# A change to a kernel

A Trainium2 kernel in raw Bass. Each change is traced through the code before it is run; then its result is given, and at the end why.

## The inputs

From the reference program:

~~~python
D_MODEL = 1024
BATCH = 1
SEQ = 256
DEPTH = 2
N_A_LAYERS = DEPTH // 2
N_B_LAYERS = DEPTH - N_A_LAYERS
CONV_WIDTH = 3
FFN_HIDDEN = -(-8 * D_MODEL // (3 * 256)) * 256
N_HEADS = 16
N_KV_GROUPS = 4
HEADS_PER_GROUP = N_HEADS // N_KV_GROUPS
HEAD_DIM = 64
L_CMP = 32
D_CMP = 16
L_SLC = 64
N_SEL = 16
WINDOW = 512
CMP_HIDDEN = 256
Q_BLOCK = 64
N_KV_SETS = 6
RMS_EPS = 1e-5
NEG_INF = -1e30
FORCE_BONUS = 1e4
DEPTH_2 = 1
ATTN_WIDTH = D_MODEL // 2
ATTN_HEAD_DIM = 64
N_ATTN_HEADS = ATTN_WIDTH // ATTN_HEAD_DIM
MLSTM_WIDTH = D_MODEL - ATTN_WIDTH
N_MLSTM_HEADS = 4
MLSTM_HEAD_DIM = MLSTM_WIDTH // N_MLSTM_HEADS
MLSTM_CHUNK = 64
CONV_WIDTH_2 = 4
DILATED_PATTERNS = ((128, 1), (512, 4), (2048, 16))
ATTN_BLOCK = 128
ATTN_SCALE = ATTN_HEAD_DIM ** -0.5
D_FF = ((8 * D_MODEL // 3 + 255) // 256) * 256
N_MOD = 6
RMS_EPS_2 = 1e-6
IN_COLS = sum(IN_SPLITS)
_drawn_inputs = setup_inputs
def setup_inputs(seed=0):
    out = dict(first_inputs(seed))
    for name, value in second_inputs(seed + 1).items():
        if name != "x":
            out[name + "_2"] = value
    return out
def setup_inputs(seed=0):
    import zlib
    import numpy as np
    out = dict(_drawn_inputs(seed))
    spreads = {}
    factors = {'kv_norm': 7.14,
     'cmp_pe_k': 8.0,
     'cmp_pe_v': 8.0,
     'b_norm': 8.0,
     'f_norm': 2.959,
     'g_mix_2': 4.337,
     'b_conv_2': 64.0,
     'b_igate_2': 200.0,
     'q_norm_g_2': 8.0,
     'k_norm_g_2': 8.0,
     'mlstm_norm_g_2': 19.65,
     'g_ffn_2': 4.078}
    for name, (base, spread) in spreads.items():
        noise = np.random.default_rng([zlib.crc32(name.encode()), seed]).standard_normal(out[name].shape)
        drawn = base * np.exp(spread * noise) if base else spread * noise
        out[name] = __import__('jax').numpy.asarray(drawn.astype(out[name].dtype))
    for name, factor in factors.items():
        out[name] = (out[name] * factor).astype(out[name].dtype)
    return out
~~~

## The kernel

This version passes the check below. Parts that the changes do not touch are left out, as marked.

~~~python
from contextlib import ExitStack
import concourse.bass as bass
from concourse import mybir
F32 = mybir.dt.float32
F32R = mybir.dt.float32r
ALU = mybir.AluOpType
ACT = mybir.ActivationFunctionType
AX_X = mybir.AxisListType.X
P = 128
T = 256
TT = T // P
D = 1024
KT = D // P
FFN = 2816
FT = FFN // P
# ... lines 16 to 40 left out
FFNS = (F0, F1, F2)
# ... lines 42 to 46 left out
def plan_chunks():
# ... lines 48 to 62 left out
    steps(F1, FT, True)
    steps(MX, 14, False)
    steps(MO, 4, False)
    steps(F2, FT, True)
    return chunks, chunk_of
CHUNKS, CHUNK_OF = plan_chunks()
def layer_kernel(nc, t, out, last_stage=7):
    ctx = ExitStack()
    def sb(name, shape, dt=F32, on=ctx):
        return on.enter_context(nc.sbuf_tensor(name, shape, dt))
    def sem(name):
        return ctx.enter_context(nc.semaphore(name))
    g_raw = sb("g_raw", [P, 2, KT, 512])
# ... lines 76 to 83 stand in the diff
    over_y.close()
    ybuf = sb("ybuf", [P, KT, T])
    gu = sb("gu", [P, 2, 2, T])
    hid_hi = sb("hid_hi", [P, 2, T], F32R)
    hid_lo = sb("hid_lo", [P, 2, T], F32R)
    rstd = sb("rstd", [P, T])
# ... lines 90 to 136 left out
    xin_hi = sb("xin_hi", [P, KT, T + 2], F32R, on=over)
    xin_lo = sb("xin_lo", [P, KT, T + 2], F32R, on=over)
# ... lines 139 to 147 left out
    qk_m = sb("qk_m", [P, KT, T], on=over)
    v_m = sb("v_m", [P, TT, 512], on=over)
    og_s = sb("og_s", [P, NM, T], on=over)
    a_col = sb("a_col", [P, TT, NM], on=over)
# ... lines 152 to 159 stand in the diff
    over_b.close()
    over_b = ExitStack()
    sb("pad_b", [P, 4096], on=over_b)
    k_dup = sb("k_dup", [P, 2, NG, T], on=over_b)
    v_tok = sb("v_tok", [P, 2, TT, T], on=over_b)
# ... lines 165 to 167 left out
    e_odd = sb("e_odd", [P, 2, 768], on=over_b)
    c_tmp = sb("c_tmp", [P, 2 * T], on=over_b)
    sb("pad_x", [P, 2 * NG * 288 - 2 * 768 - 2 * T], on=over_b)
# ... lines 171 to 181 left out
    over_b = ExitStack()
# ... lines 183 to 197 left out
    ps = ctx.enter_context(nc.psum_tensor("ps", [P, 8, 512], F32))
# ... lines 199 to 203 left out
    ada_loaded = [sem("ada_loaded0"), sem("ada_loaded1")]
# ... lines 205 to 207 left out
    g_hi_made, g_lo_made = sem("g_hi_made"), sem("g_lo_made")
    d_hi_made, d_lo_made = sem("d_hi_made"), sem("d_lo_made")
    side_hi, side_lo = sem("side_hi"), sem("side_lo")
    g_done, g_evac = sem("g_done"), sem("g_evac")
    d_done, tail_done = sem("d_done"), sem("tail_done")
    opa_hi_made, opa_made = sem("opa_hi_made"), sem("opa_made")
    opb_hi_made, opb_made = sem("opb_hi_made"), sem("opb_made")
    ahead_hi_made, ahead_lo_made = sem("ahead_hi_made"), sem("ahead_lo_made")
    xin_hi_made, xin_made = sem("xin_hi_made"), sem("xin_made")
    csil_made = sem("csil_made")
    ada_turned = sem("ada_turned")
    fold_made, cmp_tok_copied, cmp_turned = sem("fold_made"), sem("cmp_tok_copied"), sem("cmp_turned")
    ada_added, ada_summed, mod_made = sem("ada_added"), sem("ada_summed"), sem("mod_made")
    res_added = sem("res_added")
    sq_made, ss_done, rms_made = sem("sq_made"), sem("ss_done"), sem("rms_made")
# ... lines 223 to 228 stand in the diff
    kv_copied = sem("kv_copied")
    b_cmp_made, cmp_hid_done, cmp_hid_silu = sem("b_cmp_made"), sem("cmp_hid_done"), sem("cmp_hid_silu")
    kc_done, kc_made = sem("kc_done"), sem("kc_made")
    gate_done, gate_exp, gate_turned, gates_copied = (sem("gate_done"), sem("gate_exp"), sem("gate_turned"),
# ... lines 233 to 255 left out
    def pair(bank, n=T):
        return ps[:, bank, 0:2 * n].rearrange("p (a n) -> p a n", a=2)
    def evacs(g):
        return g + 1 - FT * sum(g >= f + FT for f in FFNS) - max(0, min(MO - MX_ACT, g + 1 - MX_ACT))
    def gbank(g):
        return 6 if g in (QG + 2, QG + 3, WO) else 4 + g % 4
# ... lines 262 to 282 left out
    gate_row = gu[0:48, 0, 0, :]
    vrep = gu[:, 1, :, :]
    mod_rows = (e_odd[:, 1, :], gu[:, :, :, :].rearrange("p a b t -> p (a b t)")[:, 0:768])
# ... lines 286 to 291 left out
    blk16 = small[:, 0:8]
    def c_max(q):
        return small[:, 16 + 16 * q:32 + 16 * q]
    def shift_cols(slot):
# ... lines 296 to 301 stand in the diff
    def norm_index(n):
        return n if n < 5 else n - 1
    def e_of(h):
        return (e_even if h // 2 % 2 else e_odd)[:, h % 2, :]
# ... lines 306 to 309 left out
    A_FILL = {"n0": 0, "n1": 1, "n2": 2, "attn": 3, "n5": 4, "mix": 5, "n6": 6}
    B_FILL = {"b": 4, "n3": 12}
    def piece_ready(eng, n, j):
        if n == 0:
            eng.wait_ge(x_loaded[j], 16)
        elif n in (1, 3, 6):
            eng.wait_ge(g_evac, evacs({1: AO, 3: WO, 6: MO}[n] + j))
# ... lines 317 to 321 left out
    def released(eng, c):
# ... lines 323 to 327 left out
        else:
            eng.wait_ge(g_hi_made, g + 2)
            eng.wait_ge(g_lo_made, g + 2)
# ... lines 331 to 334 left out
        for first, n, w in ((BG, 4, t["a_w_in"][0]), (AO, 4, t["a_w_out"][0]), (KV, 6, t["w_kv"]),
                            (QG, 4, t["b_w_qg"][0]), (WO, 4, t["b_w_o"][0]),
                            (MX, 14, t["w_in_2"][0]), (MO, 4, t["w_out_2"][0])):
# ... lines 338 to 351 left out
    def _(sp):
# ... lines 353 to 381 left out
        def load_ffn(f):
            c0, g0, d0, dc0 = CHUNK_OF[FFNS[f]], FFNS[f], FT * f, FT // 2 * f
            for c in range(3):
                load_g(c0 + c)
                if c == 0 and f > 0:
                    sp.wait_ge(g_done, (WO if f == 1 else MO) + 1)
                if dc0 + c >= 2:
                    sp.wait_ge(d_hi_made, 2 * (dc0 + c - 1))
                    sp.wait_ge(d_lo_made, 2 * (dc0 + c - 1))
                load_d(f, c, (dc0 + c) % 2)
            wa, wb = ffn_weights(f)
            with sp.Fori(0, 4) as i:
                for r in range(2):
                    sp.wait_ge(g_hi_made, i * 4 + (g0 + 4 + 2 * r))
                    sp.wait_ge(g_lo_made, i * 4 + (g0 + 4 + 2 * r))
                    load_pair((c0 + 3 + r) % 2, wa, wb, i * 512 + 256 * (3 + r), i * 512 + 256 * (3 + r))
                    sp.wait_ge(d_hi_made, i * 4 + (d0 + 4 + 2 * r))
                    sp.wait_ge(d_lo_made, i * 4 + (d0 + 4 + 2 * r))
# ... lines 400 to 443 left out
    def _(pool):
# ... lines 445 to 469 left out
        for a, lo, w in ((1, 0, 256), (0, 256, 128)):
# ... lines 471 to 493 left out
        for lo, w in ((0, 256), (256, 128)):
# ... lines 495 to 503 left out
        pool.tensor_tensor(fold, ident[:, 0:64], ident[:, 64:128], ALU.add).then_inc(fold_made, 1)
# ... lines 505 to 538 left out
    def _(act):
        def split_g(g):
# ... lines 541 to 544 left out
            if g >= 2:
                act.wait_ge(g_done, g - 1)
            paired = CHUNKS[c][0] == "pair"
            act.activation(part_view(g_hi, g, paired), raw_step(g), ACT.Copy).then_inc(g_hi_made, 1)
        def split_ahead(g, buf):
            c = CHUNK_OF[g]
            act.wait_ge(g_loaded[c % 2], 32 * (c // 2 + 1))
            act.activation(buf[:, :, :], raw_step(g)[:, 0:4, :], ACT.Copy).then_inc(ahead_hi_made, 1)
        def split_rest(g):
            paired = CHUNKS[CHUNK_OF[g]][0] == "pair"
            act.wait_ge(g_done, g - 1)
            act.activation(part_view(g_hi, g, paired)[:, 4:8], raw_step(g)[:, 4:8], ACT.Copy).then_inc(g_hi_made, 1)
        def gained_hi(n, j, buf, signal, gain, first=0):
            piece_ready(act, n, j)
            for k in (2 * j, 2 * j + 1):
                act.activation(buf[:, k, :], xres[:, k, :], ACT.Identity, scale=par_col(gain, first + k)).then_inc(signal, 1)
# ... lines 561 to 563 left out
        def root(n):
            act.wait_ge(ss_done, n + 1)
            e = 1 if n == 6 else 0
            act.activation(rstd[:, :], ps[:, 0, 0:T], ACT.Sqrt, scale=1.0 / D, bias=eps[:, e:e + 1]).then_inc(rms_made, 1)
        def product_and_gained(first, n, buf, signal, gain, gain_first):
            for s in range(4):
                if s < 3:
                    act.wait_ge(g_done, first + s + 1)
# ... lines 572 to 578 left out
        def hi_of_y(fills):
            for buf, signal, y0, bias in fills:
                for k in range(KT):
                    act.wait_ge(y_made, y0 + k + 1)
                    if bias is None:
                        act.activation(buf[:, k, :], ybuf[:, k, :], ACT.Copy).then_inc(signal, 1)
                    else:
                        act.activation(buf[:, k, :], ybuf[:, k, :], ACT.Identity, bias=mod_col(bias + k)).then_inc(signal, 1)
        def split_d(dslot, slot, loaded, free, j):
            act.wait_ge(d_loaded[slot], loaded)
            if free is not None:
                act.wait_ge(d_done, free)
            act.activation(d_hi[:, dslot, :], d_raw[:, slot, j, :], ACT.Copy).then_inc(d_hi_made, 1)
        def ffn(f):
            g0, d0, c0, dc0 = FFNS[f], FT * f, CHUNK_OF[FFNS[f]], FT // 2 * f
# ... lines 594 to 599 stand in the diff
                else:
                    act.activation(g, g, ACT.Silu, bias=shift_cols(r % 2)[:, 0:1]).then_inc(silu_made, 1)
                if not tail and not ahead:
                    c = c0 + (r + 2) // 2
                    act.wait_ge(g_loaded[c % 2], i * 32 + 32 * (c // 2 + 1))
                    act.wait_ge(g_done, s4 + (g0 + r + 1))
                    act.activation(part_view(g_hi, g0 + r, True), raw_cols(c % 2, r % 2, True),
                                   ACT.Copy).then_inc(g_hi_made, 1)
                act.wait_ge(hid_made, s4 + (d0 + r + 1))
                if not first or d0 + r >= 2:
                    act.wait_ge(d_done, s4 + (d0 + r - 1))
                act.activation(hid_hi[:, r % 2, :], gu[:, r % 2, 1, :], ACT.Copy).then_inc(hid_hi_made, 1)
                c = dc0 + r // 2
                if not ahead or f == 2:
                    free = None if first and d0 + r < 2 else s4 + (d0 + r - 1)
                    split_d(r % 2, c % 2, i * 16 + 16 * (c // 2 + 1), free, r % 2)
                if tail:
                    split_g(g0 + 20 + r + 2)
            split_g(g0 + 2)
            if f < 2:
                for r in range(2):
                    c = dc0 + r // 2
                    split_d(r % 2, c % 2, 16 * (c // 2 + 1), None if d0 + r < 2 else d0 + r - 1, r % 2)
            root((1, 3, 6)[f])
            if f == 2:
                act.activation(small[:, 12:14], eps[:, 0:2], ACT.Silu)
            split_g(g0 + 3)
            for r in range(4):
                step(0, r, first=True, ahead=r < 2)
            with act.Fori(1, 5) as i:
                for r in range(4):
                    step(i, r)
            for r in range(2):
                step(5, r, tail=True)
# ... lines 634 to 639 left out
        for q in range(4):
# ... lines 641 to 643 left out
            for s in range(2):
                act.activation(part_view(g_hi, s, True)[:, ks], raw_step(s)[:, ks],
                               ACT.Copy).then_inc(first_hi if q < 3 else g_hi_made, 1)
        for j in range(4):
            squares(0, j)
        for h in range(2):
            ks = slice(4 * h, 4 * h + 4)
            act.wait_ge(second_loaded[h], 32)
            if h == 0:
                act.wait_ge(g_done, CV + 1)
            act.activation(part_view(g_hi, 2, True)[:, ks], raw_step(2)[:, ks],
                           ACT.Copy).then_inc(g_hi_made if h else first_hi, 1)
        split_g(CV + 3)
        root(0)
        for i in range(8):
            act.wait_ge(g_done, CV + i + 1)
            if i >= 2:
                act.wait_ge(g_evac, i - 1)
            act.activation(gu[:, i % 2, 0, :], ps[:, gbank(CV + i), 0:T], ACT.Copy).then_inc(c_copied, 1)
            if i in SPLIT_BEHIND_COPY:
                split_g(CV + SPLIT_BEHIND_COPY[i])
        act.activation(csil[:, :], par_col("c_2", 0, 8), ACT.Silu).then_inc(csil_made, 1)
        act.wait_ge(side_loaded, 64)
        act.activation(qg_hi[:, :, :], qg_raw[:, :, :], ACT.Copy).then_inc(side_hi, 1)
        act.activation(if_hi[:, :, 0:NM], if_raw[:, :, 0:NM], ACT.Copy)
        act.activation(if_hi[:, :, 32:36], if_raw[:, :, NM:2 * NM], ACT.Copy).then_inc(side_hi, 1)
        for s in range(4):
            split_g(BG + s + 2)
            act.wait_ge(g_evac, BG + s + 1)
            act.activation(opb_hi[:, 2 * s:2 * s + 2, :], ybuf[:, 2 * s:2 * s + 2, :], ACT.Copy).then_inc(opb_hi_made, 1)
# ... lines 674 to 676 left out
        if last_stage >= 3:
# ... lines 678 to 686 left out
            def pad_copies(s):
                act.wait_ge(g_evac, evacs(KV + s))
# ... lines 689 to 692 left out
                act.activation(x[HD:P, :, 0, 0:T - 1], tiles[0:HD, :, 1:T], ACT.Copy).then_inc(kv_copied, 1)
            def key_copies(s):
                act.wait_ge(g_evac, evacs(KV + s))
# ... lines 696 to 698 left out
                act.activation(k[HD:P, :, 0, :], tiles[0:HD], ACT.Copy).then_inc(kv_copied, 1)
# ... lines 700 to 705 left out
            def tokens_copy(w):
                act.wait_ge(cmp_hid_done, w + 1)
                act.activation(hid_tok(w), ps[:, w, 0:256], ACT.Copy).then_inc(cmp_tok_copied, 1)
# ... lines 709 to 711 left out
            act.activation(hid_cmp[:, 0, :, :, :].rearrange("p a g n -> p (a g n)"), ps[:, 0, 256:384],
                           ACT.Silu).then_inc(cmp_hid_silu, 1)
# ... lines 714 to 718 left out
            for a in range(2):
                src = ps[:, 1, 256 + a * 64:256 + (a + 1) * 64].rearrange("p (g n) -> p g n", g=NG)
                act.activation(vrep[:, a, :].rearrange("p (g h n) -> p g h n", g=NG, h=4),
                               src.unsqueeze(2).to_broadcast([P, NG, 4, 16]), ACT.Silu).then_inc(cmp_hid_silu, 1)
# ... lines 723 to 771 left out
        if last_stage >= 5:
# ... lines 773 to 791 left out
            def tap_conv(s):
                act.wait_ge(act_evac, s - 3)
                for a in range(2):
                    i = 2 * ((s - 5) // 2) + a
                    act.activation(qk_m[:, i, :], zpad[:, a, 1:T + 1], ACT.Identity, scale=par_col("w_conv_2", i),
                                   bias=par_col("b_conv_2", i)).then_inc(conv_tapped, 1)
# ... lines 798 to 805 left out
            def head_log(s):
                b = MX_COLS[s]
                act.wait_ge(qk_ss, s + 1)
                act.activation(ybuf[:, 2 * b:2 * b + 2, :], pair(s % 2), ACT.Ln, scale=1.0 / HD,
                               bias=eps[:, 1:2]).then_inc(qk_root, 1)
# ... lines 811 to 832 left out
            def decay_exps(heads):
                act.wait_ge(a_made, 1)
                for m in heads:
                    act.wait_ge(arg_made, m + 1)
                    act.activation(decay[:, m, 0:256], decay[:, m, 0:256], ACT.Exp, bias=a_col[:, 0, m:m + 1])
                    act.activation(decay[:, m, 256:384], decay[:, m, 256:384], ACT.Exp,
                                   bias=a_col[:, 1, m:m + 1]).then_inc(decay_made, 1)
# ... lines 840 to 903 left out
        if last_stage >= 6:
# ... lines 905 to 920 left out
            act.activation(l_den[:, :], ps[:, gbank(MO + 2), 0:T], ACT.Square).then_inc(den_sq, 1)
# ... lines 922 to 925 left out
            for m in range(NM):
                act.wait_ge(mix_made, m + 1)
                act.activation(opa_hi[:, 4 + m, :], mix[:, m, :], ACT.Copy).then_inc(opa_hi_made, 1)
            act.wait_ge(lss_done, 4)
            for g in (F2, F2 + 1):
                c = CHUNK_OF[g]
                act.wait_ge(g_loaded[c % 2], 32 * (c // 2 + 1))
                act.activation(part_view(g_hi, g, True)[:, 0:4], raw_step(g)[:, 0:4], ACT.Copy).then_inc(ahead_hi_made, 1)
            act.wait_ge(mod_made, 2)
            for s in range(5):
                if s < 4:
                    act.wait_ge(g_done, MO + s + 1)
# ... lines 938 to 941 left out
                if s >= 1:
                    piece_ready(act, 6, s - 1)
                    for k in (2 * s - 2, 2 * s - 1):
                        act.activation(xin_hi[:, k, 0:T], xres[:, k, :], ACT.Identity,
                                       scale=gmod[:, 8 + k:9 + k]).then_inc(xin_hi_made, 1)
# ... lines 947 to 957 left out
    def _(dve):
# ... lines 959 to 963 left out
        def split_g(g):
# ... lines 965 to 967 left out
            dve.wait_ge(g_hi_made, g + 1)
            dve.tensor_tensor(part_view(g_lo, g, paired), raw_step(g), part_view(g_hi, g, paired).bitcast(F32),
                              ALU.subtract).then_inc(g_lo_made, 1)
# ... lines 971 to 974 left out
        def split_rest(g):
            paired = CHUNKS[CHUNK_OF[g]][0] == "pair"
            dve.wait_ge(g_hi_made, g + 1)
            dve.tensor_tensor(part_view(g_lo, g, paired)[:, 4:8], raw_step(g)[:, 4:8],
                              part_view(g_hi, g, paired)[:, 4:8].bitcast(F32), ALU.subtract).then_inc(g_lo_made, 1)
# ... lines 980 to 1005 left out
        def gained_lo(j, hi, lo, hi_signal, hi0, lo_signal, gain, first=0):
            for k in (2 * j, 2 * j + 1):
                dve.wait_ge(hi_signal, hi0 + k + 1)
                dve.scalar_tensor_tensor(out=lo[:, k, :], in0=xres[:, k, :], scalar=par_col(gain, first + k),
                                         in1=hi[:, k, :].bitcast(F32), op0=ALU.mult,
                                         op1=ALU.subtract).then_inc(lo_signal, 1)
        def invert_rms(n):
            dve.wait_ge(rms_made, n + 1)
            own(dve.reciprocal(rstd[:, :], rstd[:, :]))
        def fill_a(fill, gain, bias=None):
            return (opa_hi, opa_lo, opa_hi_made, 8 * A_FILL[fill], opa_made, gain, bias)
        def split_d(dslot, slot, n, j):
# ... lines 1018 to 1028 stand in the diff
                else:
                    dve.wait_ge(ada_added, i * 8 + 48 * f + k)
                    ins = dve.scalar_tensor_tensor(out=acc, in0=raw, scalar=csil[:, k:k + 1], in1=acc,
                                                   op0=ALU.mult, op1=ALU.add)
                ins.then_inc(ada_added, 1)
        def make_mod(half):
            n, rows32 = 24 * half, mod_rows[half]
            dve.wait_ge(ada_summed, half + 1)
# ... lines 1037 to 1039 left out
            dve.wait_ge(ada_turned, half + 1)
            sums = rows32.rearrange("p (c m) -> p c m", m=32)[:, :, 0]
            own(dve.tensor_tensor(mod[:, n:n + 24], sums, par_col("b_ada_2", n, 24), ALU.add))
            dve.scalar_tensor_tensor(out=gmod[:, 8 * half:8 * half + 8], in0=mod[:, n + 8:n + 16], scalar=1.0,
                                     in1=par_col("g_ffn_2" if half else "g_mix_2", 0, 8),
# ... lines 1045 to 1059 stand in the diff
                    dve.tensor_tensor(u, g, u, ALU.mult).then_inc(hid_made, 1)
# ... lines 1061 to 1066 stand in the diff
                    dve.tensor_tensor(part_view(g_lo, g0 + r, True), raw_cols(c % 2, r % 2, True),
                                      part_view(g_hi, g0 + r, True).bitcast(F32), ALU.subtract).then_inc(g_lo_made, 1)
                dve.wait_ge(hid_hi_made, s4 + (d0 + r + 1))
# ... lines 1070 to 1092 stand in the diff
                own(dve.tensor_scalar(q_gain, par_col("q_norm_g_2"), HD ** -0.5, None, ALU.mult))
            with dve.Fori(1, 5) as i:
                for r in range(4):
                    step(i, r)
            for r in range(2):
                step(5, r, tail=True)
            for k in range(KT if f == 2 else 0):
                if k < 6:
                    dve.wait_ge(tail_done, 6 + k // 2 + 1)
                else:
                    dve.wait_ge(d_done, d0 + FT)
                dve.scalar_tensor_tensor(out=xres[:, k, :], in0=pair(k // 2)[:, k % 2, :], scalar=mod_col(40 + k),
                                         in1=xres[:, k, :], op0=ALU.mult, op1=ALU.add).then_inc(res_added, 1)
            for j in range(4 if f < 2 else 0):
                if j < 3:
                    dve.wait_ge(tail_done, 3 * f + j + 1)
                else:
                    dve.wait_ge(d_done, d0 + FT)
                x = xres[:, 2 * j:2 * j + 2, :]
                dve.tensor_tensor(x, pair(j), x, ALU.add).then_inc(res_added, 1)
# ... lines 1113 to 1116 left out
        def evac(ins, g):
            ins.then_inc(g_evac, 1)
            dve.wait_ge(g_evac, evacs(g))
        dve.wait_ge(par_loaded, 16)
        for q in range(4):
# ... lines 1122 to 1124 left out
            for s in range(2):
                if q < 3:
                    dve.wait_ge(first_hi, 2 * q + s + 1)
                else:
                    dve.wait_ge(g_hi_made, s + 1)
                dve.tensor_tensor(part_view(g_lo, s, True)[:, ks], raw_step(s)[:, ks],
                                  part_view(g_hi, s, True)[:, ks].bitcast(F32),
                                  ALU.subtract).then_inc(first_lo if q < 3 else g_lo_made, 1)
# ... lines 1133 to 1157 left out
        for s in range(4):
            y = ybuf[:, 2 * s:2 * s + 2, :]
            own(dve.tensor_tensor(y, y, rstd[:, :].unsqueeze(1).to_broadcast([P, 2, T]), ALU.mult))
            dve.wait_ge(g_done, BG + s + 1)
# ... lines 1162 to 1164 left out
            dve.wait_ge(opb_hi_made, s + 1)
            dve.tensor_tensor(opb_lo[:, 2 * s:2 * s + 2, :], y, opb_hi[:, 2 * s:2 * s + 2, :].bitcast(F32),
                              ALU.subtract).then_inc(opb_made, 1)
        split_g(AO + 1)
        def add_product(first, *operand):
            hi, lo, hi_signal, hi0, lo_signal, gain, gain_first = operand
            for s in range(4):
                if s == 3:
                    gained_lo(2, hi, lo, hi_signal, hi0, lo_signal, gain, gain_first)
                dve.wait_ge(g_done, first + s + 1)
# ... lines 1175 to 1191 left out
        if last_stage >= 3:
# ... lines 1193 to 1202 left out
            def cmp_blocks(w):
                pe = par_col("cmp_pe_v" if w else "cmp_pe_k", 0, 16)
                for q in range(2):
                    x = x_cmp[:, w, :, 16 * q:16 * q + 256].rearrange("p g (n l two) -> p l g n two", l=8, two=2)
                    e = pe[:, 8 * q:8 * q + 8].unsqueeze(2).unsqueeze(3).to_broadcast([P, 8, NG, 16])
                    dve.tensor_tensor(b_cmp[:, 8 * q:8 * q + 8, :, :], x[:, :, :, :, 0], e, ALU.add).then_inc(b_cmp_made, 1)
# ... lines 1209 to 1283 left out
            def shift(h):
                dve.wait_ge(scored, h + 1)
                dve.wait_ge(bias_made, h + 1)
                for a, b, lo, w in SOFTMAX:
                    i = 4 * (h % 2) + 2 * a + b
                    src = ps[:, 2 * (h % 2) + (1 - a), b * w:(b + 1) * w]
                    bias = bias_h[:, h % 2, 0:256] if a else bias_h[:, h % 2, 256:384]
# ... lines 1291 to 1496 left out
        if last_stage >= 6:
# ... lines 1498 to 1518 left out
            dve.scalar_tensor_tensor(out=l_root[:, :], in0=l_den[:, :], scalar=1e-6 * P, in1=ps[:, gbank(MO + 3), 0:T],
                                     op0=ALU.mult, op1=ALU.add).then_inc(lms_made, 1)
# ... lines 1521 to 1535 left out
            for s in range(5):
                if s < 3:
                    split_rest(MO + s + 2)
                if s < 4:
                    dve.wait_ge(g_done, MO + s + 1)
# ... lines 1541 to 1546 left out
                if s == 1:
                    dve.wait_ge(xin_hi_made, 1)
                    dve.tensor_tensor(xin_lo[:, :, T:T + 2], mod[:, 24:32].unsqueeze(2).to_broadcast([P, KT, 2]),
                                      xin_hi[:, :, T:T + 2].bitcast(F32), ALU.subtract)
                for k in ((), (0, 1), (), (2, 3), (4, 5, 6, 7))[s]:
                    dve.wait_ge(xin_hi_made, k + 1)
                    dve.scalar_tensor_tensor(out=xin_lo[:, k, 0:T], in0=xres[:, k, :], scalar=gmod[:, 8 + k:9 + k],
                                             in1=xin_hi[:, k, 0:T].bitcast(F32), op0=ALU.mult,
                                             op1=ALU.subtract).then_inc(xin_made, 1)
# ... lines 1556 to 1562 left out
    def _(pe):
        def g_step(g, hi, lo, ready, tokens_out=False, waited=False, ks=range(KT), first_half=None, ahead=None,
                   hi_ready=None, late_lo=False):
            slot = g % 2
            b = gbank(g)
            if not waited and ks[0] == 0:
                pe.wait_ge(g_hi_made, g + 1)
                if not late_lo:
                    pe.wait_ge(g_lo_made, g + 1)
                if g >= 4:
                    g_free(g - 4)
            passes = ((0, 2), (1,)) if hi_ready else ((0, 1), (2,)) if late_lo else ((0, 1, 2),)
            for i, products in enumerate(passes):
                if late_lo and i == 1:
                    pe.wait_ge(g_lo_made, g + 1)
                for k in ks:
                    if hi_ready and i == 0:
                        hi_ready(k)
                    elif hi_ready or i == 0:
                        ready(k)
                    if first_half is not None:
                        hi, lo = first_half if k < 4 else (opa_hi, opa_lo)
                    w_hi, w_lo = (w[:, k, :] for w in ahead) if ahead else (w[:, slot, k, :] for w in (g_hi, g_lo))
                    sides = ((w_hi, hi), (w_hi, lo), (w_lo, hi))
                    for a in range(2):
                        for n in products:
                            wt, xt = sides[n][0], sides[n][1][:, k, :]
                            st = dict(start=(k == 0 and n == 0 and (a == 0 or g >= F2)),
                                      stop=(k == KT - 1 and n == passes[-1][-1]), skip_group_check=True)
                            if g >= F2:
                                mm = pe.matmul(gate_and_up(g)[:, a, 0:T + 2], wt[:, a * P:(a + 1) * P], xt, **st)
                            elif tokens_out:
                                mm = pe.matmul(pair(b)[:, a, :], xt[:, a * P:(a + 1) * P], wt, **st)
                            else:
# ... lines 1597 to 1606 stand in the diff
                return
            pe.wait_ge(g_evac, evacs(g))
        def no_wait(k):
            pass
        def filled(signal, before, per=1):
            return lambda k: pe.wait_ge(signal, before + k // per + 1)
        def a_filled(fill):
            return filled(opa_made, 8 * A_FILL[fill])
        def a_hi_filled(fill):
            return filled(opa_hi_made, 8 * A_FILL[fill])
        def sum_squares(n):
            pe.wait_ge(sq_added, norm_index(n) + 1)
            parts = 1 if n < 4 else 2
# ... lines 1620 to 1622 left out
        def ada_rows(half):
            pe.wait_ge(ada_added, 48 * (half + 1))
# ... lines 1625 to 1633 left out
        def both_squares():
# ... lines 1635 to 1637 left out
                for k in (2 * j, 2 * j + 1):
                    mm = pe.matmul(ps[:, 0, 0:T], gain_sq[:, k, :], ybuf[:, k, :], start=(k == 0), stop=(k == KT - 1))
            mm.then_inc(ss_done, 1)
            pe.wait_ge(sq_added, 5)
# ... lines 1642 to 1654 stand in the diff
                pe.wait_ge(d_lo_made, i * 4 + (d0 + r + 1))
                pe.wait_ge(hid_lo_made, i * 4 + (d0 + r + 1))
                for a in range(KT):
                    for n, (w, x) in enumerate(((d_hi, hid_hi), (d_hi, hid_lo), (d_lo, hid_hi))):
                        mm = pe.matmul(pair(a // 2)[:, a % 2, :], w[:, r % 2, a * P:(a + 1) * P], x[:, r % 2, :],
                                       start=(s == 0 and a % 2 == 0 and n == 0), stop=(s == FT - 1 and n == 2),
                                       skip_group_check=True)
                    if s == FT - 1 and a in (1, 3, 5):
# ... lines 1663 to 1677 stand in the diff
            with pe.Fori(1, 5) as i:
                for r in range(4):
                    both(i, r, None)
            d_step(5, 0, 20)
            d_step(5, 1, 21)
        pe.wait_ge(consts, c_basic)
        unread(18)
        def by_quarter(s, q):
            def ready(k):
                if k == 2 * q:
                    if q < 3:
                        pe.wait_ge(first_hi, 2 * q + s + 1)
                        pe.wait_ge(first_lo, 2 * q + s + 1)
                    else:
                        pe.wait_ge(g_hi_made, s + 1)
                        pe.wait_ge(g_lo_made, s + 1)
                if s == 0:
                    pe.wait_ge(opa_made, k + 1)
            return ready
        for q in range(4):
            for s in range(2):
                g_step(CV + s, opa_hi, opa_lo, by_quarter(s, q), waited=True, ks=range(2 * q, 2 * q + 2))
        sum_squares(0)
        def third_step(k):
            if k == 0:
                pe.wait_ge(first_hi, 7)
            if k == 4:
                pe.wait_ge(g_hi_made, 3)
        g_step(CV + 2, opa_hi, opa_lo, third_step, waited=True, late_lo=True)
        for s in range(3, 8):
            g_step(CV + s, opa_hi, opa_lo, no_wait, late_lo=True)
        for s in range(4):
            g_step(BG + s, opa_hi, opa_lo, no_wait, late_lo=True)
        for s in range(4):
            if s == 0:
                g_step(AO, opb_hi, opb_lo, filled(opb_made, 0, 2), hi_ready=filled(opb_hi_made, 0, 2))
# ... lines 1714 to 1720 stand in the diff
                pe.wait_ge(b_cmp_made, 2 * w + 2)
                pe.wait_ge(g_loaded[c % 2], 32 * (c // 2 + 1))
                for l in range(16):
                    q = 64 * (l % 2)
                    mm = pe.matmul(ps[q:q + 64, w, 0:256], b_cmp[:, l, :, :].rearrange("p g n -> p (g n)"),
                                   w1_view(c % 2)[:, l, :], start=(l < 2), stop=(l >= 14), skip_group_check=True)
                mm.then_inc(cmp_hid_done, 1)
            def cmp_turn(w):
                pe.wait_ge(fold_made, 1)
                pe.wait_ge(cmp_tok_copied, w + 1)
                for a in range(2):
                    mm = pe.matmul(ps[:, w, 256 + 64 * a:320 + 64 * a], hid_tok(w)[:, a * P:(a + 1) * P], fold,
                                   start=True, stop=True, skip_group_check=True)
                mm.then_inc(cmp_turned, 1)
            for s in range(6):
                if s == 0:
                    g_step(KV, opa_hi, opa_lo, a_filled("n2"), hi_ready=a_hi_filled("n2"))
                else:
                    g_step(KV + s, opa_hi, opa_lo, no_wait, tokens_out=s in (3, 5), late_lo=True)
                if s == 1:
                    sum_squares(2)
                if s == 2:
                    pe.wait_ge(g_evac, evacs(KV))
# ... lines 1744 to 1773 left out
            pe.wait_ge(g_evac, evacs(KV + 4))
            for k in range(KT):
                pe.wait_ge(opb_made, B_FILL["b"] + k + 1)
# ... lines 1777 to 1780 left out
            g_step(QG, opb_hi, opb_lo, no_wait)
# ... lines 1782 to 1788 left out
            pe.wait_ge(g_evac, evacs(KV + 5))
# ... lines 1790 to 1800 left out
            def query_units(first, n):
                for u in range(first, first + n):
# ... lines 1803 to 1805 left out
                    if u == KT:
                        pe.wait_ge(g_evac, evacs(QG + 2))
                    g_step(s, opb_hi, opb_lo, no_wait, ks=range(k, k + 1))
# ... lines 1809 to 1827 left out
            def values(j):
# ... lines 1829 to 1840 left out
                for e in range(2):
                    pe.matmul(ps[HD * e:HD * e + HD, 7, 0:T], vc_blk[:, 2 * j + e, :], pct[:, j // 4, :],
                              start=False, stop=True, skip_group_check=True).then_inc(pv_done, 1)
            pe.wait_ge(g_evac, evacs(QG))
            pe.wait_ge(ada_turned, 1)
            scores(0)
            g_step(QG + 1, opb_hi, opb_lo, no_wait, ks=range(5))
            scores(1)
            g_step(QG + 1, opb_hi, opb_lo, no_wait, ks=range(5, KT))
            query_units(0, 3)
            pe.wait_ge(kc_made, 4)
            pe.wait_ge(g_evac, evacs(QG + 1))
# ... lines 1853 to 1874 left out
            pe.wait_ge(g_evac, evacs(QG + 2))
# ... lines 1876 to 1878 left out
            pe.wait_ge(g_evac, evacs(QG + 3))
# ... lines 1880 to 1905 left out
            out_units(0, 7, 1)
            out_units(1, 2, 6)
            for s in (2, 3):
                if s == 2:
# ... lines 1910 to 1916 stand in the diff
            for a, lo, w in ((1, 0, 256), (0, 256, 128)):
                for i, r in ((0, 4), (1, 16)):
                    mm = pe.matmul(ps[:, 1, lo:lo + w], comb[0:r, i, a * P:(a + 1) * P], comb[0:r, i, 0:w],
                                   start=(i == 0), stop=(i == 1))
            mm.then_inc(comb_done, 1)
            unread(5)
            def gate_inputs():
                pe.wait_ge(rms_made, 6)
                for k in range(KT):
                    for n, (w, x) in enumerate(((if_hi, opa_hi), (if_hi, opa_lo), (if_lo, opa_hi))):
# ... lines 1927 to 1984 left out
            for s in range(14):
                if s == 0:
                    g_step(MX, opa_hi, opa_lo, a_filled("n5"), hi_ready=a_hi_filled("n5"))
                else:
                    g_step(MX + s, opa_hi, opa_lo, no_wait, tokens_out=s in MX_V, late_lo=True)
# ... lines 1990 to 2029 left out
        if last_stage >= 6:
            def mix_step(s, ks, ahead=None):
                g_step(MO + s, None, None, a_filled("mix") if s == 0 else no_wait, ks=ks, first_half=(dil_hi, dil_lo),
                       waited=ahead is not None, ahead=ahead)
# ... lines 2034 to 2037 left out
            def lstm_sums(heads):
                for m in heads:
                    pe.wait_ge(ls_made, m + 1)
                    for s in range(2):
                        mm = pe.matmul(ps[:, m, s * P:T], v_m[:, s, m * P:(m + 1) * P],
                                       decay[:, m, 256 * s:256 + 128 * s], start=(s == 0), stop=(s == 1),
                                       skip_group_check=True)
                    mm.then_inc(num_done, 1)
                for s in range(2):
                    for m in heads:
                        mm = pe.matmul(ps[32 * m:32 * m + 32, gbank(MO + 2), s * P:T], ones[:, 0:32],
                                       decay[:, m, 256 * s:256 + 128 * s], start=(s == 0), stop=(s == 1),
                                       skip_group_check=True)
# ... lines 2051 to 2084 left out
            mix_step(3, range(4), (mo3_hi, mo3_lo))
            mix_step(0, range(4, 8))
            mix_step(1, range(4, 8))
            for s in (2, 3):
                pe.wait_ge(g_hi_made, MO + s + 1)
# ... lines 2090 to 2096 stand in the diff
    return a.reshape(-1, P)
def kernel(**inputs):
    import numpy as np
    import concourse.bacc as bacc
# ... lines 2101 to 2123 left out
~~~

## The check

Each version is built for the chip and then run in the instruction-level simulator with its race detector on. The run must end, and the outputs must be finite and agree with the reference within bounds. A version can fail by a data race, a semaphore race, a deadlock, NaN or inf, wrong values, a read of memory that it has not written, or a refusal by the build. The simulator fills memory that was never written with NaN and refuses most reads of bytes that still belong to an earlier tile.

## Change 1, to the kernel above

~~~diff
--- before.py
+++ after.py
@@ -76,8 +76,8 @@
     g_hi = sb("g_hi", [P, 2, KT, 256], F32R)
     g_lo = sb("g_lo", [P, 2, KT, 256], F32R)
     xres = sb("xres", [P, KT, T])
-    opa_hi = sb("opa_hi", [P, KT, T], F32R)
-    opa_lo = sb("opa_lo", [P, KT, T], F32R)
+    opa = sb("opa", [P, KT, 2 * T], F32R)
+    opa_hi, opa_lo = opa[:, :, 0:T], opa[:, :, T:2 * T]
     over_y = ExitStack()
     mo3_hi = sb("mo3_hi", [P, 4, T], F32R, on=over_y)
     mo3_lo = sb("mo3_lo", [P, 4, T], F32R, on=over_y)
@@ -152,8 +152,8 @@
     sb("pad_a", [P, 8192 - 7168 - 8], on=over)
     ctx.push(over)
     over_b = ExitStack()
-    opb_hi = sb("opb_hi", [P, KT, T], F32R, on=over_b)
-    opb_lo = sb("opb_lo", [P, KT, T], F32R, on=over_b)
+    opb = sb("opb", [P, KT, 2 * T], F32R, on=over_b)
+    opb_hi, opb_lo = opb[:, :, 0:T], opb[:, :, T:2 * T]
     d_raw = sb("d_raw", [P, 2, 2, D], on=over_b)
     d_hi = sb("d_hi", [P, 2, D], F32R, on=over_b)
     d_lo = sb("d_lo", [P, 2, D], F32R, on=over_b)
@@ -223,6 +223,7 @@
     y_made = sem("y_made")
     sq_added, ms_made = sem("sq_added"), sem("ms_made")
     c_copied = sem("c_copied")
+    cross_done, cross_copied, gu_summed = sem("cross_done"), sem("cross_copied"), sem("gu_summed")
     gu_made, gate_scaled, k_copied, r_turned = sem("gu_made"), sem("gate_scaled"), sem("k_copied"), sem("r_turned")
     silu_made, hid_made, hid_hi_made, hid_lo_made = (sem("silu_made"), sem("hid_made"),
                                                      sem("hid_hi_made"), sem("hid_lo_made"))
@@ -296,6 +297,7 @@
         return small[:, 48 + 2 * slot:50 + 2 * slot]
     def gate_and_up(g):
         return ps[:, 4 + 2 * (g % 2):6 + 2 * (g % 2), :]
+    HI_COLS, LO_COLS, BOTH_COLS = slice(0, T), slice(T, 2 * T), slice(0, 2 * T)
     def kv_tiles(s):
         return gu[:, s % 4 // 2 if s >= 2 else s, :, :]
     q_gain = small[:, 8:9]
@@ -594,6 +596,11 @@
             def step(i, r, tail=False, first=False, ahead=False):
                 s4 = i * 4
                 g = gu[:, r % 2, 0, :]
+                if f < 2:
+                    act.wait_ge(cross_done, s4 + (d0 + r + 1))
+                    if not first or d0 + r >= 2:
+                        act.wait_ge(hid_lo_made, s4 + (d0 + r - 1))
+                    act.activation(gu[:, r % 2, :, :], gate_and_up(r)[:, :, T:2 * T], ACT.Copy).then_inc(cross_copied, 1)
                 act.wait_ge(gu_made, s4 + (d0 + r + 1))
                 if f < 2:
                     act.activation(g, g, ACT.Silu).then_inc(silu_made, 1)
@@ -1018,11 +1025,12 @@
             dve.wait_ge(d_hi_made, n)
             dve.tensor_tensor(d_lo[:, dslot, :], d_raw[:, slot, j, :], d_hi[:, dslot, :].bitcast(F32),
                               ALU.subtract).then_inc(d_lo_made, 1)
-        def ada_pair(f, i, q):
+        def ada_pair(f, i, q, halves_made=(0, 1)):
             m0 = 24 * f + q
-            dve.wait_ge(ada_loaded[q % 2], i * 32 + 16 * (m0 // 2 + 1))
             acc = ada_acc[:, bass.ds(i * 512 + 3072 * f, 512)]
-            for half in range(2):
+            for half in halves_made:
+                if half == 0:
+                    dve.wait_ge(ada_loaded[q % 2], i * 32 + 16 * (m0 // 2 + 1))
                 k, raw = 2 * q + half, ada_raw[:, q % 2, half, :]
                 if k == 0:
                     ins = dve.tensor_scalar(acc, raw, csil[:, 0:1], None, ALU.mult)
@@ -1045,15 +1053,23 @@
                                      op0=ALU.add, op1=ALU.mult).then_inc(mod_made, 1)
         def ffn(f, norm, follow=None):
             g0, d0, c0, dc0 = FFNS[f], FT * f, CHUNK_OF[FFNS[f]], FT // 2 * f
-            def step(i, r, tail=False, ahead=False):
+            def step(i, r, tail=False, ahead=False, first=False):
                 s4 = i * 4
                 g, u = gu[:, r % 2, 0, :], gu[:, r % 2, 1, :]
+                factor = rstd[:, :].unsqueeze(1).to_broadcast([P, 2, T])
+                with_ada = f < 2 and not tail and not ahead
                 dve.wait_ge(g_done, s4 + (g0 + r + 1))
                 if f == 2:
                     dve.tensor_copy(shift_cols(r % 2).unsqueeze(2), gate_and_up(r)[:, :, T:T + 1])
-                product = gate_and_up(r)[:, :, 0:T] if f == 2 else pair(gbank(g0 + r))
-                dve.tensor_tensor(gu[:, r % 2, :, :], product,
-                                  rstd[:, :].unsqueeze(1).to_broadcast([P, 2, T]), ALU.mult).then_inc(gu_made, 1)
+                    dve.tensor_tensor(gu[:, r % 2, :, :], gate_and_up(r)[:, :, 0:T], factor, ALU.mult).then_inc(gu_made, 1)
+                else:
+                    dve.wait_ge(cross_copied, s4 + (d0 + r + 1))
+                    dve.tensor_tensor(gu[:, r % 2, :, :], gate_and_up(r)[:, :, 0:T], gu[:, r % 2, :, :],
+                                      ALU.add).then_inc(gu_summed, 1)
+                    dve.wait_ge(gu_summed, s4 + (d0 + r + 1))
+                    dve.tensor_tensor(gu[:, r % 2, :, :], gu[:, r % 2, :, :], factor, ALU.mult).then_inc(gu_made, 1)
+                if with_ada:
+                    ada_pair(f, i, r, (0,))
                 dve.wait_ge(gu_made, s4 + (d0 + r + 1))
                 dve.wait_ge(silu_made, s4 + (d0 + r + 1))
                 if f < 2:
@@ -1061,6 +1077,8 @@
                 else:
                     dve.scalar_tensor_tensor(out=u, in0=u, scalar=shift_cols(r % 2)[:, 1:2], in1=g,
                                              op0=ALU.add, op1=ALU.mult).then_inc(hid_made, 1)
+                if f < 2 and not (first and r < 3):
+                    split_d((r - 1) % 2, (dc0 + (r + 3) // 2) % 2, s4 + (d0 + r), (r - 1) % 2)
                 if not tail and not ahead:
                     c = c0 + (r + 2) // 2
                     dve.wait_ge(g_hi_made, s4 + (g0 + r + 3))
@@ -1070,23 +1088,22 @@
                 dve.tensor_tensor(hid_lo[:, r % 2, :], u, hid_hi[:, r % 2, :].bitcast(F32),
                                   ALU.subtract).then_inc(hid_lo_made, 1)
                 c = dc0 + r // 2
-                if not ahead or f == 2:
+                if f == 2 or (tail and r == 1):
                     split_d(r % 2, c % 2, s4 + (d0 + r + 1), r % 2)
-                elif r == 0:
+                elif ahead and r == 0:
                     split_d(1, c % 2, d0 + 2, 1)
                 if tail and r == 0:
                     split_g(g0 + 22)
                 elif ahead and r == 0:
                     split_g(g0 + 3)
-                if f < 2:
-                    if not tail and not ahead:
-                        ada_pair(f, i, r)
+                if with_ada:
+                    ada_pair(f, i, r, (1,))
             split_g(g0 + 2)
             if f < 2:
                 split_d(0, dc0 % 2, d0 + 1, 0)
             invert_rms(norm)
             for r in range(4):
-                step(0, r, ahead=r < 2)
+                step(0, r, ahead=r < 2, first=True)
             if f == 1:
                 dve.wait_ge(mod_made, 1)
                 own(dve.tensor_tensor(gmod[:, 0:8], gmod[:, 0:8], par_col("final_norm", 0, 8), ALU.mult))
@@ -1597,10 +1614,38 @@
                                 mm = pe.matmul(pair(b)[:, a, :], wt[:, a * P:(a + 1) * P], xt, **st)
             if ks[-1] == KT - 1:
                 mm.then_inc(g_done, 1)
+        def product(g, parts, x, k, cols, start=False):
+            for a in range(2):
+                mm = pe.matmul(gate_and_up(g)[:, a, cols], parts[:, g % 2, k, a * P:(a + 1) * P], x[:, k, cols],
+                               start=start, stop=(k == KT - 1), skip_group_check=True)
+            return mm
+        def opening_step(g, x, hi_ready, ready):
+            pe.wait_ge(g_hi_made, g + 1)
+            pe.wait_ge(g_lo_made, g + 1)
+            pe.wait_ge(g_evac, evacs(g - 3))
+            for k in range(KT):
+                hi_ready(k)
+                product(g, g_hi, x, k, HI_COLS, start=(k == 0))
+                if k < KT - 1:
+                    product(g, g_lo, x, k, HI_COLS)
+            for k in range(KT):
+                ready(k)
+                mm = product(g, g_hi, x, k, LO_COLS)
+            mm.then_inc(cross_done, 1)
+            product(g, g_lo, x, KT - 1, HI_COLS).then_inc(g_done, 1)
+        def wide_step(g, x, n):
+            pe.wait_ge(g_hi_made, n)
+            for k in range(KT):
+                mm = product(g, g_hi, x, k, BOTH_COLS, start=(k == 0))
+            mm.then_inc(cross_done, 1)
+            pe.wait_ge(g_lo_made, n)
+            for k in range(KT):
+                mm = product(g, g_lo, x, k, HI_COLS)
+            mm.then_inc(g_done, 1)
         def g_free(g):
             for f, first in enumerate(FFNS):
                 if first <= g < first + FT:
-                    pe.wait_ge(hid_made, FT * f + g - first + 1)
+                    pe.wait_ge(gu_summed, FT * (f + 1))
                     return
             if MX_ACT <= g < MO:
                 pe.wait_ge(act_evac, g - MX_ACT + 1)
@@ -1642,13 +1687,16 @@
             for k in range(2):
                 mm = pe.matmul(ps[:, 4, 0:T], ones[:, :], gu[:, 1, k, :], start=(k == 0), stop=(k == 1))
             mm.then_inc(ss_done, 1)
-        def ffn(f, norm, hi, lo, ready, hi_ready):
+        def ffn(f, norm, x, ready, hi_ready):
             g0, d0 = FFNS[f], FT * f
-            g_step(g0, hi, lo, ready, hi_ready=hi_ready)
             if f == 2:
+                g_step(g0, xin_hi, xin_lo, ready, hi_ready=hi_ready)
                 sum_squares(norm)
-            g_step(g0 + 1, hi, lo, no_wait, late_lo=True)
-            if f < 2:
+                g_step(g0 + 1, xin_hi, xin_lo, no_wait, late_lo=True)
+            else:
+                opening_step(g0, x, hi_ready, ready)
+                pe.wait_ge(g_evac, evacs(g0 - 1))
+                wide_step(g0 + 1, x, g0 + 2)
                 sum_squares(norm)
             def d_step(i, r, s):
                 pe.wait_ge(d_hi_made, i * 4 + (d0 + r + 1))
@@ -1663,15 +1711,14 @@
                         mm.then_inc(tail_done, 1)
                 mm.then_inc(d_done, 1)
             def both(i, r, s):
-                pe.wait_ge(g_hi_made, i * 4 + (g0 + r + 3))
-                pe.wait_ge(g_lo_made, i * 4 + (g0 + r + 3))
                 if f == 2:
+                    pe.wait_ge(g_hi_made, i * 4 + (g0 + r + 3))
+                    pe.wait_ge(g_lo_made, i * 4 + (g0 + r + 3))
                     pe.wait_ge(gu_made, i * 4 + (d0 + r + 1))
-                elif s is None or s >= 2:
-                    pe.wait_ge(hid_made, i * 4 + (d0 + r - 1))
+                    g_step(g0 + r + 2, xin_hi, xin_lo, no_wait, waited=True)
                 else:
-                    g_free(g0 + s + 2 - 4)
-                g_step(g0 + r + 2, hi, lo, no_wait, waited=True)
+                    pe.wait_ge(gu_summed, i * 4 + (d0 + r + 1))
+                    wide_step(g0 + r + 2, x, i * 4 + (g0 + r + 3))
                 d_step(i, r, s)
             for r in range(4):
                 both(0, r, r)
@@ -1714,7 +1761,7 @@
             else:
                 g_step(AO + s, opb_hi, opb_lo, no_wait, late_lo=True)
         if last_stage >= 2:
-            ffn(0, 1, opa_hi, opa_lo, a_filled("n1"), a_hi_filled("n1"))
+            ffn(0, 1, opa, a_filled("n1"), a_hi_filled("n1"))
         if last_stage >= 3:
             def cmp_hidden(w):
                 c = CHUNKS.index(("cmp", w))
@@ -1910,7 +1957,7 @@
                     pe.wait_ge(g_evac, evacs(WO))
                 g_step(WO + s, opa_hi, opa_lo, no_wait, late_lo=True)
         if last_stage >= 4:
-            ffn(1, 3, opb_hi, opb_lo, filled(opb_made, B_FILL["n3"]), filled(opb_hi_made, B_FILL["n3"]))
+            ffn(1, 3, opb, filled(opb_made, B_FILL["n3"]), filled(opb_hi_made, B_FILL["n3"]))
         if last_stage >= 5:
             both_squares()
             pe.wait_ge(consts, c_comb)
@@ -2090,7 +2137,7 @@
                 pe.wait_ge(g_lo_made, MO + s + 1)
                 mix_step(s, range(4, 8))
         if last_stage >= 7:
-            ffn(2, 6, xin_hi, xin_lo, filled(xin_made, 0), filled(xin_hi_made, 0))
+            ffn(2, 6, None, filled(xin_made, 0), filled(xin_hi_made, 0))
     return ctx
 _OUT = (P, KT, T)
 def feature_rows(a):
~~~

### Trace

1. The hunks in order.
- `opa` replaces two tensors with one `[P, KT, 2T]` of the same bytes. `opa_hi` and `opa_lo` become strided views.
- `opb` gets the same treatment.
- Semaphores `cross_done`, `cross_copied` and `gu_summed` are added.
- `HI_COLS` is 0:256, `LO_COLS` is 256:512, `BOTH_COLS` is 0:512.
- ACT `step`, f < 2: a copy of PSUM columns 256:512 into `gu[:, r % 2]`.
- DVE `ada_pair` is split in halves.
- DVE `step`: a sum, then the scale. `split_d` moves one step later.
- PE: `product`, `opening_step` and `wide_step`. `g_free` now waits on `gu_summed`.
- PE `ffn` and `both` use them for f < 2, and three callers change.

2. Shapes and banks. `gate_and_up(g)` is banks 4,5 for even g and 6,7 for odd. One `a` is one bank, and 512 fp32 columns fill exactly 2 KiB. From the names, CV=0, BG=8, AO=12, F0=16, KV=38, QG=44, WO=48, F1=52, so `gate_and_up(r)` on ACT and DVE names the same banks as `gate_and_up(g0 + r)`. The Trainium skill (PSUM page) limits a matmul to one bank, and the new one stays inside it.

3. Do the start flags lose a sum? In `wide_step` k=0 starts over all 512 columns of each bank. Later `g_lo` products add to 0:256. In `opening_step` the first HI product clears the bank's bits, the LO products then overwrite columns 256:512 once and add for k ≥ 1. The result is hi·hi + lo·hi in the left half and hi·lo in the right, so the sum is right.

4. Are the banks free at the opening? For g=16, `evacs(13)`=14 frees banks 4,5 (g=12,13), and `evacs(15)`=16 frees 6,7 before g=17. For g=52, `evacs(49)` covers WO and WO+1; WO itself and QG+2, QG+3 used bank 6, which `evacs(51)` covers. In the loop, `wide_step(g0 + r + 2)` waits `gu_summed >= 4i + d0 + r + 1`, the DVE sum of step r, which itself follows `cross_copied`. Both readers of the reused banks are finished.

5. Is `gu[r % 2]` free when ACT writes it? At f=0, r=2 ACT waits `hid_lo_made >= 1`, the last DVE read of step 0's `u`; ACT's own hid_hi copy comes earlier in its sequence, and DVE waited `hid_hi_made` before that subtraction. At i=1, r=0 the wait is 4-1=3, step 2. Last, i=5, r=1: 20, step 19. Each is the step two before. The slot is free.

6. The moved `split_d` on DVE. With f=0: index 0 before the steps, index 1 in `ahead`, r=0. r=1 and r=2 of the first trip skip. r=3 does index 2: slot 0, raw chunk (0+3)%2=1, matching index 2//2=1, wait 3. At i=1: r=0 does index 3 with slot 1, chunk 1, wait 4; r=1 does index 4 with chunk 0. Tail: r=0 index 19, r=1 index 20, then index 21 with wait 22. In all 22.
Can it deadlock? `d_step(r)` on PE needs index r, made in DVE step r+1 after `hid_made`. That needs `g_done` and `cross_done` for g0+r+1, issued by PE in `both(r-1)`, earlier. ACT's d_hi for index r waits `d_done` d0+r-1, and PE's `d_step(r-2)` supplies it. The chain always points backwards.

7. `ada_pair` halves: half 0 waits for the load, half 1 follows on the same queue with the same raw slot. Its wait on `ada_added` still counts i·8+48f+k. No count changes.

8. Who touches a bank while another engine does? In `wide_step` the quoted order is `mm.then_inc(cross_done, 1)` after the hi products, then `pe.wait_ge(g_lo_made, n)`, then 16 matmuls `product(g, g_lo, x, k, HI_COLS)` and `g_done`. ACT does `act.wait_ge(cross_done, s4 + (d0 + r + 1))` and reads `gate_and_up(r)[:, :, T:2 * T]`. It does not wait for `g_done`. The bytes are disjoint, 0:256 against 256:512, but the banks are identical and all 128 partitions are involved.

9. Is some other wait hiding this for the first trips? ACT runs `root` before step 0, waiting `ss_done`, which PE signals in `sum_squares(norm)` after both g0 and g0+1 are issued. MATMULs complete in program order, so r=0 and r=1 are covered. That includes `opening_step`, whose final lo product also follows `cross_done`.
At f=0, r=2: PE in `both(0,0)` waits `gu_summed >= 1`, runs g=18 into banks 4,5, raises `cross_done` to 3, waits `g_lo_made >= 19`, and writes banks 4,5 again. ACT's waits are `cross_done >= 3` and `hid_lo_made >= 1`. The latter is signalled by DVE step 0, before DVE step 2 waits `g_done >= 19`. Nothing ACT has waited for covers the lo products of g=18.

10. Could the g_lo wait, or ACT's earlier steps, order it? `g_lo_made` 19 comes from `split_g(g0 + 2)` on DVE, before step 0, so PE does not pause there at all. ACT step 1 waits `hid_made` 2 and so on, all for g=17 data. Neither `cross_copied` nor `gu_summed` holds PE between the two passes. The same pattern repeats in a middle trip, i=3, r=1: ACT needs `cross_done` 14 while PE writes g=29 into banks 6,7; and in the tail, g=37.

11. Does disjointness of columns excuse it? The Trainium skill (PSUM page) says no: a TensorE write and a ScalarE read in the same bank × quadrant collide even at disjoint columns, and the guard must be by bank. The DVE sum is sound on this point, since it waits `g_done` as well as `cross_copied`.

12. Remaining places. Totals of SBUF do not grow. Views `opa_hi[:, k, :]` stay contiguous in the last dim; uses in omitted lines cannot be judged. `g_free` for KV waits `gu_summed >= 22`, met once f=0 ends. ACT reads PSUM and writes fp32 SBUF, which is legal.

13. Arithmetic, counts and slot reuse hold. The surviving fault is the ACT copy of cross columns against PE's lo products in the same banks, unordered from step 2 of the first FFN onward. The forecast is a report of a PSUM bank conflict. The doubt is whether the detector judges by bank rather than by bytes.

Verdict before the run: it fails with a data race (chance of passing: 17 in 100).

### Result

The version failed with a data race.

~~~text
PsumBankConflict: PSUM bank conflict (core 0): Activation READ(ps) and the earlier PE WRITE(ps) both use PSUM bank 4, partitions 0-31, and nothing orders them: the earlier instruction is PE instruction #899 and engine Activation is only synchronized with PE instructions through #884.
Prior Instruction I-4685 :  PE Matmult out=[dt.float32@ps_set+2048:[[4096, 128], [1, 256]]] in=[dt.float32r@opa_set+3584:[[4096, 128], [1, 256]], dt.float32r@g_lo_set+1792:[[4096, 128], [1, 128]]] start_tensor_calc=False stop_tensor_calc=True tile_size=(128, 128) tile_position=(0, 0) 
Current Instruction I-866 : ACT Activation wait:S[hid_lo_made]>=1 out=[dt.float32@gu_set:[[1024, 128], [1, 512]]] in=[dt.float32@ps_set+2304:[[4096, 128], [512, 2], [1, 256]], 0, 1, 0] func=ActivationFunctionType.Copy  update:S[cross_copied]++1
~~~

## Trying a fix

Steps 8 to 10 found it: PE #899, with `g_lo` and `opa`, is a lo product of `wide_step` in bank 4; the Activation copy knows PE only through #884, the `cross_done` matmul. The copy must wait for `g_done`, which closes both passes.

~~~diff
--- before.py
+++ after.py
@@ -598,5 +598,5 @@
                 g = gu[:, r % 2, 0, :]
                 if f < 2:
-                    act.wait_ge(cross_done, s4 + (d0 + r + 1))
+                    act.wait_ge(g_done, s4 + (g0 + r + 1))
                     if not first or d0 + r >= 2:
                         act.wait_ge(hid_lo_made, s4 + (d0 + r - 1))
~~~

The last lo product raises `g_done`, so the copy in every trip of both FFNs now follows all PE writes to its banks, and `gu_summed` still holds back their reuse. No cycle appears: step r's `g_lo` part was made two DVE steps earlier. `cross_done` keeps counting unwaited, which harms nothing. The remaining risk is a second fault behind the first, chiefly strided `opa` or `opb` views in left-out lines. Chance of passing: 87 in 100.

The patched version passed the check.

The run confirms that making the ACT copy wait for `g_done` removes the conflict and leaves no other fault that the check sees; the patched version was not run on a chip. The patch cures the fault. It gives up the overlap of the copy with the lo products. `cross_done` is now raised in `opening_step` and `wide_step` but waited for nowhere printed, so it could be removed. No other hunk was tested alone. The fix's note on the `g_lo` parts is inexact for the first steps of an FFN: `split_g(g0 + 2)` makes the part of step 2 before step 0, and `split_g(g0 + 3)` makes the part of step 3 within step 0. Both come earlier than the note says, so its conclusion that no cycle appears stands.

## Why change 1 failed

The deciding rule is that two engines need an order per bank × 32-partition quadrant, whichever columns they touch; the PSUM page gives it and the message applies it. Before the change only DVE read these products, behind `dve.wait_ge(g_done, s4 + (g0 + r + 1))`. On a chip the overlap would be harmful (not run): the PSUM page reports `PSUM_COLLISION` and mostly wrong data for the colliding reader, disjoint columns included.

The trace in hindsight. The forecast was right. Steps 8 and 9 decided it and hold: step 8 set the lo products against ACT's only signal, and step 9 found the first exposed trip, which the message confirms. The result settles the doubt in step 13: the detector judges by bank, not by bytes. The later trips in step 10 (g=29, g=37) follow from the same code, but the message names only the first pair. Step 12 leaves the uses of the strided views in left-out lines open; the patched version, which keeps those views, passed.

To carry over. When a semaphore on an earlier matmul lets another engine access part of a PSUM bank, check every later matmul that nothing orders after that access, by bank and quadrant, not by column range.
